# A change to a kernel

A Trainium2 kernel in Tile. Each change is traced through the code before it is run; then its result is given, and at the end why.

## The inputs

From the reference program:

~~~python
D_MODEL = 1024
BATCH = 1
SEQ = 128
DEPTH = 2
DEC_BATCH = 1
DEC_SEQ = 512
PAST_LEN = 128
GRID_W = 64
CONV_W = 512
N_HEADS = 8
HEAD_DIM = 64
ATTN_W = N_HEADS * HEAD_DIM
POOL_W = 512
POOL_SIZES = (2, 4, 8, 16)
POOL_GROUP = POOL_W // len(POOL_SIZES)
N_BRANCH = 3
BRANCH_W = 512
WIN_H_MAX = 8
WIN_W = 16
Q_BLK_W = 16
K_BAND_W = Q_BLK_W + WIN_W
CTX_Q_BLOCK = 128
D_FF = 2816
CONV_K = 3
EPS = 1e-6
IN_W = 3 * CONV_W + 3 * ATTN_W + POOL_W + N_BRANCH * D_MODEL
kernel_name = "hybrid_diffusion_prefix_trunk_step"
F32 = jnp.float32
_drawn_inputs = setup_inputs
def setup_inputs(seed: int = 0) -> dict:
    key = jax.random.key(seed)
    ks = jax.random.split(key, 24)
    nrm = jax.random.normal
    D = D_MODEL
    return {
        "x_prompt": nrm(ks[0], (BATCH, SEQ, D), F32),
        "x_sample": nrm(ks[1], (DEC_BATCH, DEC_SEQ, D), F32),
        "cache_kv": nrm(ks[2], (DEC_BATCH, DEPTH, 2, N_HEADS, PAST_LEN, HEAD_DIM), F32),
        "c": nrm(ks[3], (DEC_BATCH, D), F32),
        "c_ctx": nrm(ks[4], (D,), F32),
        "w_mod": nrm(ks[5], (DEPTH, D, 6 * D), F32) * (0.5 * D ** -0.5),
        "b_mod": nrm(ks[6], (DEPTH, 6 * D), F32) * 0.02,
        "g_norm1": 1.0 + 0.02 * nrm(ks[7], (DEPTH, D), F32),
        "g_norm2": 1.0 + 0.02 * nrm(ks[8], (DEPTH, D), F32),
        "w_in": nrm(ks[9], (DEPTH, D, IN_W), F32) * D ** -0.5,
        "conv_w": nrm(ks[10], (DEPTH, CONV_K, CONV_W), F32) * CONV_K ** -0.5,
        "rpb": nrm(ks[11], (DEPTH, N_HEADS, 2 * WIN_H_MAX - 1, 2 * WIN_W - 1), F32) * 0.1,
        "pool_w": nrm(ks[12], (DEPTH, len(POOL_SIZES), POOL_GROUP, POOL_GROUP), F32) * POOL_GROUP ** -0.5,
        "pool_scale": 1.0 + 0.02 * nrm(ks[13], (DEPTH, POOL_W), F32),
        "w_branch": nrm(ks[14], (DEPTH, N_BRANCH, BRANCH_W, D), F32) * BRANCH_W ** -0.5,
        "w_out": nrm(ks[15], (DEPTH, D, D), F32) * D ** -0.5,
        "ffn_w_up": nrm(ks[16], (DEPTH, D, 2 * D_FF), F32) * D ** -0.5,
        "ffn_conv": nrm(ks[17], (DEPTH, CONV_K, D_FF), F32) * CONV_K ** -0.5,
        "ffn_w_down": nrm(ks[18], (DEPTH, D_FF, D), F32) * D_FF ** -0.5,
        "g_final": 1.0 + 0.02 * nrm(ks[19], (D,), F32),
    }
def setup_inputs(seed=0):
    import zlib
    import numpy as np
    out = dict(_drawn_inputs(seed))
    spreads = {}
    factors = {'cache_kv': 3.418,
     'g_norm1': 2.813,
     'g_norm2': 6.731,
     'rpb': 23.856,
     'pool_scale': 8.0,
     'g_final': 8.174}
    for name, (base, spread) in spreads.items():
        noise = np.random.default_rng([zlib.crc32(name.encode()), seed]).standard_normal(out[name].shape)
        drawn = base * np.exp(spread * noise) if base else spread * noise
        out[name] = __import__('jax').numpy.asarray(drawn.astype(out[name].dtype))
    for name, factor in factors.items():
        out[name] = (out[name] * factor).astype(out[name].dtype)
    return out
~~~

## The kernel

This version passes the check below.

~~~python
from contextlib import ExitStack
import numpy as np
import concourse.bacc as bacc
import concourse.bass as bass
import concourse.tile as tile
from concourse import mybir
from concourse._compat import with_exitstack
from concourse.bass_utils import run_bass_kernel_spmd
F32 = mybir.dt.float32
F32R = mybir.dt.float32r
AF = mybir.ActivationFunctionType
ALU = mybir.AluOpType
P = 128
D = 1024
KD = D // P
L = 2
NLAT = 512
NCTX = 128
N = NLAT + NCTX
HALF = 320
HL = 256
HC = 64
DFF = 2816
KF = DFF // P
EPS = 1e-6
BIG = 1e30
BAND = (0, 8, 24, 32)
VAR = (0, 1, 1, 2)
NTMP = 5
NRAW = 3
NW = 2
NLEAD = 3
SPARE = [(0, 512, ("qk", 10), ("qk", 10)), (512, 1024, ("qk", 10), ("qk", 10))]
KSPARE = (4, 4, 3)
FTAGS = [("yc", 8)] + [("g", 2)] * 2 + [("vm", 9)] * 9 + [("qk", 10)] * 10
VECN = {"b_mod": 48, "g1": 8, "g2": 8, "conv_w": 12, "ffn_conv": 66, "pool_scale": 4, "g_final": 8}
VEC = {}
NVEC = 0
for _name, _n in VECN.items():
    VEC[_name] = NVEC
    NVEC += _n * (1 if _name == "g_final" else 2)
PARTS = ((0, 11), (11, 22))
KSPLIT = (6, 5)
PADW = 644
LAT0, CTX0 = 1, 515
PPW = 672
PLAT0, PCTX0 = 8, 536
def halves(ap, n):
    return ap.rearrange("p (c n) -> p c n", c=2)
@with_exitstack
def hybrid_kernel(ctx: ExitStack, tc: tile.TileContext, a):
    nc = tc.nc
    const = ctx.enter_context(tc.tile_pool(name="const", bufs=1))
    wp = ctx.enter_context(tc.tile_pool(name="wp", bufs=1))
    act = ctx.enter_context(tc.tile_pool(name="act", bufs=1))
    sm = ctx.enter_context(tc.tile_pool(name="sm", bufs=3))
    psm = ctx.enter_context(tc.tile_pool(name="psm", bufs=2, space=bass.MemoryType.PSUM))
    pss = ctx.enter_context(tc.tile_pool(name="pss", bufs=2, space=bass.MemoryType.PSUM))
    dram = ctx.enter_context(tc.tile_pool(name="dram", bufs=1, space=bass.MemoryType.DRAM))
    vecs = const.tile([P, NVEC], F32, name="vecs")
    ident_four = const.tile([P, P + 2], F32, name="ident")
    ident, four = ident_four[:, :P], ident_four[:, P:]
    mask = const.tile([P, 3, 256], F32, name="mask")
    ones = const.tile([P, 1], F32, name="ones")
    nc.vector.memset(ones, 1.0)
    eps = const.tile([P, 1], F32, name="eps")
    nc.vector.memset(eps, EPS)
    def vec(name, l, i, n=1):
        o = VEC[name] + l * VECN[name] + i
        return vecs[:, o:o + n]
    mod = [const.tile([P, 48, 2], F32, name=f"mod{l}") for l in range(L)]
    scale1 = [const.tile([P, 2, 8, 2], F32, name=f"scale1_{l}") for l in range(L)]
    xs = dram.tile([P, KD, N], F32, name="xs")
    count = [0]
    turn = [0]
    mturn = [0]
    busy = [False]
    fturn = [0]
    lows = [None]
    def uid(s):
        count[0] += 1
        return f"{s}_{count[0]}"
    def big(tag, bufs, dt=F32):
        return act.tile([P, N], dt, tag=tag, bufs=bufs, name=uid(tag))
    def tmp(dt=F32, width=N):
        t = act.tile([P, PPW], dt, tag="tmp", bufs=NTMP, name=uid("tmp"))
        return t[:, :width]
    def mmps(own=None):
        mturn[0] += 1
        apart = mturn[0] % 3 == 0 and not busy[0] if own is None else own
        if apart:
            return psm.tile([P, 2, 512], F32, tag="m3", bufs=1, name=uid("m3"))
        return psm.tile([P, 2, 512], F32, tag="mm", name=uid("mm"))
    def smps():
        return pss.tile([P, 512], F32, tag="ps", name=uid("ps"))
    def block(src, n=1024, spare=None):
        raw = wp.tile([P, 1024], F32, tag="raw", bufs=NRAW, name=uid("raw"))
        nc.sync.dma_start(raw[:, :n], src)
        parts = []
        if spare is None:
            hi = wp.tile([P, 1024], F32R, tag="hi", bufs=NW, name=uid("hi"))
            lo = wp.tile([P, 1024], F32R, tag="lo", bufs=NW, name=uid("lo"))
            parts.append((0, n, hi, lo))
        else:
            for c0, c1, th, tl in spare:
                parts.append((c0, c1, big(*th, F32R), big(*tl, F32R)))
        for c0, c1, hi, lo in parts:
            nc.scalar.copy(hi[:, :c1 - c0], raw[:, c0:c1])
            lows[0] = nc.vector.tensor_tensor(lo[:, :c1 - c0], raw[:, c0:c1], hi[:, :c1 - c0].bitcast(F32), ALU.subtract)
        return parts
    def cols(blk, k, w=P):
        for c0, c1, hi, lo in blk:
            if c0 <= k * w < c1:
                return hi[:, k * w - c0:(k + 1) * w - c0], lo[:, k * w - c0:(k + 1) * w - c0]
    def gemm(ps, wts, xt, chunks=(0, 1)):
        n = len(wts)
        def go(k, w, v, first, last):
            for c in chunks:
                nc.tensor.matmul(ps[:, c, :HALF], lhsT=w, rhs=v[:, c * HALF:(c + 1) * HALF], start=first, stop=last)
        for k in range(n):
            go(k, wts[k][0], xt[k][0], k == 0, False)
            go(k, wts[k][0], xt[k][1], False, False)
        for k in range(n):
            go(k, wts[k][1], xt[k][0], False, k == n - 1)
    def split(src, hi, lo):
        nc.scalar.copy(hi, src)
        return nc.vector.tensor_tensor(lo, src, hi.bitcast(F32), ALU.subtract)
    def load_cond():
        out = []
        for name in ("c", "c_ctx"):
            t = act.tile([P, 1152], F32, tag="bm", bufs=2, name=uid("cond"))[:, :D]
            nc.sync.dma_start(t, a[name].to_broadcast([P, D]))
            nc.scalar.activation(t, t, AF.Silu)
            out.append(t)
        return out
    def mod_block(l, i, cond):
        acc = sm.tile([P, 2, 2], F32, tag="macc", name=uid("macc"))
        for hf in range(2):
            turn[0] += 1
            tag, w = (("pt", 768), ("kc", 512), ("pt", 768), ("vca", 512))[turn[0] % 4]
            raw = act.tile([P, w], F32, tag=tag, bufs=2 if tag == "pt" else 1, name=uid("mraw"))[:, :512]
            nc.sync.dma_start(raw, a["w_mod"][l, i, :, hf * 512:(hf + 1) * 512])
            for s in range(2):
                scr = big("yt", 1)
                nc.vector.scalar_tensor_tensor(scr[:, :512], raw, 1.0, cond[s][:, hf * 512:(hf + 1) * 512],
                                               ALU.mult, ALU.mult, accum_out=acc[:, s, hf:hf + 1])
        nc.vector.scalar_tensor_tensor(
            mod[l][:, i, :], acc[:, :, 0], vec("b_mod", l, i), acc[:, :, 1], ALU.add, ALU.add)
    def mod_scale(l, which, k):
        i = (1, 4)[which] * 8 + k
        nc.vector.tensor_scalar(scale1[l][:, which, k, :], mod[l][:, i, :], 1.0,
                                vec(("g1", "g2")[which], l, k), ALU.add, ALU.mult)
    def squares(x, c, n=1):
        acc = None
        for k in range(KD):
            sq = tmp() if n == 2 else act.tile([P, 384], F32, tag="s", bufs=4, name=uid("sq"))[:, :HALF]
            nc.scalar.activation(sq, x[k][:, c * HALF:(c + n) * HALF], AF.Square)
            if acc is None:
                acc = sq
                warm = sm.tile([P, 1], F32, tag="warm", bufs=1, name=uid("warm"))
                nc.scalar.activation(warm, sq[:, 0:1], AF.Sqrt)
            else:
                nc.vector.tensor_tensor(acc, acc, sq, ALU.add)
        return acc
    def rsqrt(st, v, r, t):
        nc.scalar.activation(t, st, AF.Sqrt, bias=eps, scale=1.0 / D)
        nc.vector.tensor_scalar(v, st, 1.0 / D, EPS, ALU.mult, ALU.add)
        nc.vector.reciprocal(r, t)
        nc.vector.scalar_tensor_tensor(t, v, -0.5, r, ALU.mult, ALU.mult)
        nc.vector.tensor_tensor(t, t, r, ALU.mult)
        nc.vector.scalar_tensor_tensor(r, t, 1.5, r, ALU.add, ALU.mult)
    def rstd(x, c, n=1):
        acc = squares(x, c, n)
        st = smps()
        for i in range(n):
            for b, o in enumerate((0, 128, 192)):
                nc.tensor.matmul(st[:, 3 * i + b:3 * i + b + 1], lhsT=acc[:, i * HALF + o:i * HALF + o + P], rhs=ones,
                                 start=True, stop=True)
        v, r, t = (sm.tile([P, 6], F32, tag=f"r{s}", name=uid(f"r{s}"))[:, :3 * n] for s in "vrt")
        rsqrt(st[:, :3 * n], v, r, t)
        out = []
        for i in range(n):
            rb = smps()
            for b, (o, w) in enumerate(((0, 128), (128, 128), (256, 64))):
                nc.tensor.matmul(rb[:, o:o + w], lhsT=r[:, 3 * i + b:3 * i + b + 1].to_broadcast([P, P]),
                                 rhs=ident[:, P - w:], start=True, stop=True)
            out.append(rb)
        return out
    def half_tiles(n=2):
        t = act.tile([P, 768], F32, tag="pt", bufs=2, name=uid("xr"))
        return [t[:, i * HALF:(i + 1) * HALF] for i in range(n)]
    def norm_tile(x, l, which, h, rb, k, c, t, on_pool):
        half = slice(c * HALF, (c + 1) * HALF)
        nc.vector.tensor_tensor(t, rb[:, :HALF], x[k][:, half], ALU.mult)
        sh = mod[l][:, (0, 3)[which] * 8 + k, :]
        sc = scale1[l][:, which, k, :]
        if on_pool:
            nc.gpsimd.tensor_scalar(t[:, :HL], t[:, :HL], sc[:, 0:1], sh[:, 0:1], ALU.mult, ALU.add)
        else:
            nc.scalar.activation(t[:, :HL], t[:, :HL], AF.Identity, bias=sh[:, 0:1], scale=sc[:, 0:1])
        nc.gpsimd.tensor_scalar(t[:, HL:], t[:, HL:], sc[:, 1:2], sh[:, 1:2], ALU.mult, ALU.add)
        split(t, h[k][0][:, half], h[k][1][:, half])
    def norm(x, l, which, h, rb):
        rbs = rb + rstd(x, 1)
        for c in range(2):
            for k in range(KD):
                if k % 2 == 0:
                    ts = half_tiles()
                norm_tile(x, l, which, h, rbs[c], k, c, ts[k % 2], k % 2)
    def pair_tiles(n, tag, bufs):
        return [(big(tag, bufs, F32R), big(tag, bufs, F32R)) for _ in range(n)]
    def lat(t):
        return t.rearrange("p (c n) -> p c n", c=2)[:, :, 0:HL]
    def ctxv(t):
        return t.rearrange("p (c n) -> p c n", c=2)[:, :, HL:HALF]
    def h2(t, w):
        return t.rearrange("p (c n) -> p c n", c=2)
    def proj_in(l, i, h):
        blk = block(a["w_in"][l, i])
        ps = mmps()
        gemm(ps, [cols(blk, k) for k in range(KD)], h)
        return ps
    def lead_block(src, i):
        return block(src(i), spare=SPARE if i >= NW else None)
    def leading(n, src, h):
        pss_ = [mmps() for _ in range(n)]
        blks = [lead_block(src, i) for i in range(n)]
        for c in range(2):
            for b, p in zip(blks, pss_):
                gemm(p, [cols(b, k) for k in range(KD)], h, chunks=(c,))
        return pss_
    def padded():
        t = tmp(width=PADW)
        nc.gpsimd.memset(t[:, 0:1], 0.0)
        nc.gpsimd.memset(t[:, 513:515], 0.0)
        nc.gpsimd.memset(t[:, 643:644], 0.0)
        return t
    def pad_views(t):
        return (h2(t[:, LAT0:LAT0 + NLAT], HL), h2(t[:, CTX0:CTX0 + NCTX], HC))
    def dwconv(t, name, l, i, n):
        acc = tmp(width=PADW)
        w = [vec(name, l, j * n + i) for j in range(3)]
        inner = slice(1, PADW - 1)
        nc.scalar.activation(acc[:, inner], t[:, inner], AF.Copy, scale=w[1])
        nc.vector.scalar_tensor_tensor(acc[:, inner], t[:, 0:PADW - 2], w[0], acc[:, inner], ALU.mult, ALU.add)
        nc.vector.scalar_tensor_tensor(acc[:, inner], t[:, 2:PADW], w[2], acc[:, inner], ALU.mult, ALU.add)
        return acc
    def load_x(src):
        out = []
        for k in range(KD):
            t = big("mx", 8)
            nc.sync.dma_start(t, src[:, k, :])
            out.append(t)
        return out
    def qkv(l, h, first):
        qs, ks = [], []
        def evac_q(ps):
            q = big("qk", 10)
            blocked = q[:, 0:NLAT].rearrange("p (j r i) -> p r j i", j=4, i=16)
            for c in range(2):
                nc.scalar.activation(blocked[:, 4 * c:4 * c + 4],
                                     ps[:, c, 0:HL].rearrange("p (r j i) -> p r j i", j=4, i=16), AF.Copy, scale=-0.125)
            nc.scalar.activation(h2(q[:, NLAT:], HC), ps[:, :, HL:HALF], AF.Copy, scale=-0.125)
            qs.append(q)
        def evac_k(ps):
            t = len(ks)
            kt = big("qk", 10)
            nc.scalar.copy(h2(kt[:, :NLAT], HL), ps[:, :, 0:HL])
            nc.scalar.copy(h2(kt[:, NLAT:], HC), ps[:, :, HL:HALF])
            nc.sync.dma_start(a["o_k"][l, t * P:(t + 1) * P, :], kt[:, NLAT:])
            ks.append(kt)
        for p in first or leading(NLEAD, lambda i: a["w_in"][l, 12 + i], h):
            evac_q(p)
        for t in range(NLEAD, 4):
            evac_q(proj_in(l, 12 + t, h))
        for t in range(4):
            evac_k(proj_in(l, 16 + t, h))
        vps = [mmps() for _ in range(3)]
        for b in range(4):
            blk = block(a["w_v"][l, b])
            for i in range(5):
                o = vps[i // 2][:, i % 2, :]
                tok = slice(i * P, (i + 1) * P)
                for kk in range(2):
                    k = 2 * b + kk
                    wh, wl = cols(blk, kk, 512)
                    xh, xl = h[k]
                    nc.tensor.matmul(o, lhsT=xh[:, tok], rhs=wh, start=(k == 0), stop=False)
                    nc.tensor.matmul(o, lhsT=xh[:, tok], rhs=wl, start=False, stop=False)
                    nc.tensor.matmul(o, lhsT=xl[:, tok], rhs=wh, start=False, stop=(k == KD - 1))
        vn = []
        for i in range(5):
            t = big("mx", 8)
            (nc.scalar.copy if i % 2 else nc.vector.tensor_copy)(t[:, :512], vps[i // 2][:, i % 2, :])
            vn.append(t)
        vb = [[big("vm", 9) for _ in range(2)] for _ in range(4)]
        vc = big("vm", 9)
        nc.sync.dma_start(vc[0:64, :512], vn[2][0:64, :512])
        nc.sync.dma_start(vc[64:128, :512], vn[4][64:128, :512])
        place = ((0, 0), (0, 64), (1, 0), (1, 64), (2, 64), (3, 0), (3, 64), (4, 0))
        for j in range(4):
            for r in range(8):
                ti, po = place[r]
                po += BAND[j]
                nc.sync.dma_start(vb[j][r // 4][(r % 4) * 32:(r % 4) * 32 + 32, :512], vn[ti][po:po + 32, :512])
        nc.sync.dma_start(a["o_v"][l], vc[:, :512])
        return qs, ks, vb, vc
    def softmax(s_ps, w, bias):
        s = act.tile([P, 384], F32, tag="s", bufs=4, name=uid("s"))
        m = sm.tile([P, 1], F32, tag="m", name=uid("m"))
        z = sm.tile([P, 1], F32, tag="z", name=uid("z"))
        if bias is not None:
            nc.vector.tensor_tensor_reduce(s[:, :w], s_ps[:, :w], bias, 1.0, 3e38, ALU.add, ALU.min, accum_out=m)
            src = s[:, :w]
        else:
            nc.vector.tensor_reduce(m, s_ps[:, :w], axis=mybir.AxisListType.X, op=ALU.min)
            src = s_ps[:, :w]
        nc.scalar.activation(s[:, :w], src, AF.Exp, bias=m, scale=-1.0, accum_out=z)
        nc.vector.reciprocal(z, z)
        nc.vector.tensor_scalar(s[:, :w], s[:, :w], z, None, ALU.mult)
        return s
    def attention(l, qs, ks, vb, vc):
        kc = act.tile([P, 512], F32, tag="kc", bufs=1, name=uid("kc"))
        nc.sync.dma_start(kc, a["kc"][l].rearrange("p t n -> p (t n)"))
        vca = act.tile([P, 512], F32, tag="vca", bufs=1, name=uid("vca"))
        nc.sync.dma_start(vca, a["vc"][l])
        ya = []
        todo = []
        def behind(ins):
            if todo:
                with tc.issue_after(ins.ins):
                    todo.pop()()
        def unit(t, j, bms):
            pt = act.tile([P, 768], F32, tag="pt", bufs=2, name=uid("pt")).rearrange("p (b e q) -> p b e q", b=3, e=2)
            sps = mmps(True)
            for e in range(2):
                hs = slice(e * 64, e * 64 + 64)
                kb = ks[t][hs, 0:NLAT].rearrange("p (r w) -> p r w", w=64)[:, :, BAND[j]:BAND[j] + 32]
                nc.tensor.matmul(sps[:, e, 0:256].rearrange("p (r c) -> p r c", c=32),
                                 lhsT=qs[t][hs, j * P:(j + 1) * P], rhs=kb, start=True, stop=True)
            for e in range(2):
                hs = slice(e * 64, e * 64 + 64)
                nc.tensor.matmul(sps[:, e, 256:384], lhsT=qs[t][hs, j * P:(j + 1) * P],
                                 rhs=kc[hs, t * P:(t + 1) * P], start=True, stop=True)
            for e in range(2):
                s = softmax(sps[:, e, :], 384, bms[e][:, VAR[j], :])
                tp = smps()
                for b in range(3):
                    ins = nc.tensor.transpose(tp[:, b * P:(b + 1) * P], s[:, b * P:(b + 1) * P], ident)
                nc.scalar.copy(pt[:, :, e, :], tp[:, :384].rearrange("p (b q) -> p b q", b=3))
                behind(ins)
            def values():
                if j == 0:
                    yts.append(big("yt", 1))
                y = smps()
                for b in range(3):
                    v = vb[j][b] if b < 2 else vca
                    for e in range(2):
                        nc.tensor.matmul(y[e * 64:e * 64 + 64, 0:P], lhsT=v[:, t * P + e * 64:t * P + e * 64 + 64],
                                         rhs=pt[:, b, e, :], start=(b == 0), stop=(b == 2))
                nc.vector.tensor_copy(
                    yts[t].rearrange("p (c n) -> p c n", c=2)[:, :, 0:HL]
                    .rearrange("p c (r w) -> p c r w", w=64)[:, :, :, 16 * j:16 * j + 16],
                    y[:, 0:P].rearrange("p (c r i) -> p c r i", c=2, i=16))
            todo.append(values)
        def context(t):
            pt = act.tile([P, 768], F32, tag="pt", bufs=2, name=uid("pt")).rearrange("p (b e q) -> p b e q", b=3, e=2)
            for e in range(2):
                hs = slice(e * 64, e * 64 + 64)
                sp = smps()
                nc.tensor.matmul(sp[:, 0:P], lhsT=qs[t][hs, NLAT:N], rhs=ks[t][hs, NLAT:N], start=True, stop=True)
                s = softmax(sp, P, None)
                tp = smps()
                ins = nc.tensor.transpose(tp[:, 0:P], s[:, 0:P], ident)
                nc.scalar.copy(pt[:, 0, e, :], tp[:, 0:P])
                behind(ins)
            def values():
                y = smps()
                for e in range(2):
                    nc.tensor.matmul(y[e * 64:e * 64 + 64, 0:P], lhsT=vc[:, t * P + e * 64:t * P + e * 64 + 64],
                                     rhs=pt[:, 0, e, :], start=True, stop=True)
                nc.vector.tensor_copy(ctxv(yts[t]), h2(y[:, 0:P], HC))
                yh, yl = big("qk", 10, F32R), big("qk", 10, F32R)
                split(yts[t], yh, yl)
                ya.append((yh, yl))
            todo.append(values)
        yts = []
        for t in range(4):
            bms = []
            for e in range(2):
                bm = act.tile([P, 1152], F32, tag="bm", bufs=2, name=uid("bm")).rearrange("p (v n) -> p v n", v=3)
                bms.append(bm)
                nc.gpsimd.memset(bm[:, :, 256:384], 0.0)
                nc.sync.dma_start(bm[:, :, 0:256], a["bias"][l, 2 * t + e])
                nc.gpsimd.tensor_tensor(bm[:, :, 0:256], mask, bm[:, :, 0:256], ALU.subtract)
            for j in range(4):
                unit(t, j, bms)
            context(t)
        todo.pop()()
        return ya
    def short_conv(l, t, h):
        if True:
            ps = proj_in(l, 4 + t, h)
            cg = tmp()
            nc.scalar.copy(h2(cg, HALF), ps[:, :, :HALF])
            ps = proj_in(l, 8 + t, h)
            pr = padded()
            for dst, src, g in zip(pad_views(pr), (ps[:, :, 0:HL], ps[:, :, HL:HALF]), (lat(cg), ctxv(cg))):
                nc.vector.tensor_tensor(dst, src, g, ALU.mult)
            cv = dwconv(pr, "conv_w", l, t, 4)
            ps = proj_in(l, t, h)
            y = tmp()
            for dst, src, g in zip((lat(y), ctxv(y)), (ps[:, :, 0:HL], ps[:, :, HL:HALF]), pad_views(cv)):
                nc.vector.tensor_tensor(dst, src, g, ALU.mult)
            yh, yl = big("yc", 8, F32R), big("yc", 8, F32R)
            split(y, yh, yl)
        return yh, yl
    def pool_sums(l, g, h):
        ps = proj_in(l, 24 + g, h)
        pz = tmp(width=PPW)
        nc.gpsimd.memset(pz[:, 0:PLAT0], 0.0)
        nc.gpsimd.memset(pz[:, PLAT0 + NLAT:PCTX0], 0.0)
        nc.gpsimd.memset(pz[:, PCTX0 + NCTX:PPW], 0.0)
        nc.scalar.copy(h2(pz[:, PLAT0:PLAT0 + NLAT], HL), ps[:, :, 0:HL])
        nc.scalar.copy(h2(pz[:, PCTX0:PCTX0 + NCTX], HC), ps[:, :, HL:HALF])
        s, y = tmp(width=PPW), tmp(width=PPW)
        src, step, width = pz, 1, PPW
        for _ in range(g + 1):
            width -= step
            nc.vector.tensor_tensor(s[:, :width], src[:, :width], src[:, step:step + width], ALU.add)
            src, step, s, y = s, step * 2, y, s
        s, y = y, s[:, :N]
        cn = tmp()
        nc.sync.dma_start(cn, a["inv_cnt"][g])
        half = step // 2
        for v, o, n in ((lat, PLAT0, NLAT), (ctxv, PCTX0, NCTX)):
            nc.vector.tensor_tensor(v(y), h2(s[:, o - half:o - half + n], n // 2), v(cn), ALU.mult)
            nc.vector.tensor_tensor(v(y), v(y), h2(pz[:, o:o + n], n // 2), ALU.subtract)
        dh, dl = big("mx", 8, F32R), big("mx", 8, F32R)
        split(y, dh, dl)
        return dh, dl
    def pool_project(l, g, d, pw):
        ps = mmps()
        gemm(ps, [cols(pw, g)], [d])
        y = tmp()
        nc.scalar.activation(h2(y, HALF), ps[:, :, :HALF], AF.Copy, scale=vec("pool_scale", l, g))
        yh, yl = big("vm", 9, F32R), big("vm", 9, F32R)
        split(y, yh, yl)
        return yh, yl
    def aside(ins, side, n):
        with tc.issue_after(ins.ins):
            for f in side[:n]:
                f()
        del side[:n]
    def branch(l, b, h, ys, merged, last=False, side=[]):
        parts = []
        for mp in range(4):
            for mi in range(2):
                m = 2 * mp + mi
                ps = proj_in(l, 28 + 8 * b + m, h)
                if mi == 0:
                    blk = block(a["w_branch"][l, b, mp])
                g = big("g", 2)
                nc.scalar.activation(h2(g, HALF), ps[:, :, :HALF], AF.Sigmoid)
                ps = mmps()
                gemm(ps, [cols(blk, mi * 4 + k) for k in range(4)], ys)
                if b == 0:
                    merged.append(big("mx", 8))
                    ins = nc.vector.tensor_tensor(h2(merged[m], HALF), ps[:, :, :HALF], h2(g, HALF), ALU.mult)
                else:
                    nc.vector.tensor_tensor(h2(g, HALF), ps[:, :, :HALF], h2(g, HALF), ALU.mult)
                    ins = nc.vector.tensor_tensor(merged[m], merged[m], g, ALU.add)
                if last:
                    hi, lo = big("yc", 8, F32R), big("vm", 9, F32R)
                    ins = split(merged[m], hi, lo)
                    parts.append((hi, lo))
                aside(ins, side, 1)
        return parts
    def residual(l, x, ps, m, part, chunks=(0, 1)):
        gt = mod[l][:, part * 8 + m, :]
        lo, hi = chunks[0], chunks[-1] + 1
        xv = h2(x[m], HALF)[:, lo:hi]
        for s, sl in enumerate((slice(0, HL), slice(HL, HALF))):
            ins = nc.vector.scalar_tensor_tensor(xv[:, :, sl], ps[:, lo:hi, sl], gt[:, s:s + 1], xv[:, :, sl],
                                                 ALU.mult, ALU.add)
        return ins
    def project(l, x, get, part, xt, n_last, side=[]):
        for m in range(KD - n_last):
            ps = mmps()
            gemm(ps, get(m), xt)
            aside(residual(l, x, ps, m, part), side, 2)
        if n_last:
            ms = range(KD - n_last, KD)
            blks = {m: get(m, i) for i, m in enumerate(ms)}
            pp = {m: mmps() for m in ms}
            for c in range(2):
                for m in ms:
                    gemm(pp[m], blks[m], xt, chunks=(c,))
                    residual(l, x, pp[m], m, part, chunks=(c,))
                if c == 0:
                    rb = rstd(x, 0)
            return rb
    def ffn_block(src, n=1024):
        fturn[0] += 1
        if fturn[0] % 3:
            return block(src, n)
        y = ("yc", 8)
        return block(src, n, [(0, 512, y, y), (512, n, y, y)])
    def feed_forward(l, x, h):
        lead = leading(NLEAD, lambda i: a["w_up"][l, i], h)
        side = []
        if l + 1 < L:
            cond = load_cond()
            side = mods(l, range(40, 48), cond) + mods(l + 1, range(48), cond)
        for f0, f1 in PARTS:
            gs = []
            for f in range(f0, f1):
                if f < NLEAD:
                    ps = lead[f]
                else:
                    blk = ffn_block(a["w_up"][l, f])
                    ps = mmps()
                    gemm(ps, [cols(blk, k) for k in range(KD)], h)
                u = padded()
                for dst, src in zip(pad_views(u), (ps[:, :, 0:HL], ps[:, :, HL:HALF])):
                    nc.scalar.copy(dst, src)
                cv = dwconv(u, "ffn_conv", l, f, KF)
                nc.scalar.activation(cv[:, 1:PADW - 1], cv[:, 1:PADW - 1], AF.Gelu_apprx_tanh)
                blk = ffn_block(a["w_up"][l, KF + f])
                ps = mmps()
                gemm(ps, [cols(blk, k) for k in range(KD)], h)
                y = tmp()
                for dst, src, g in zip((lat(y), ctxv(y)), (ps[:, :, 0:HL], ps[:, :, HL:HALF]), pad_views(cv)):
                    nc.vector.tensor_tensor(dst, src, g, ALU.mult)
                i = 2 * (f - f0)
                gh, gl = big(*FTAGS[i], F32R), big(*FTAGS[i + 1], F32R)
                ins = split(y, gh, gl)
                gs.append((gh, gl))
                aside(ins, side, 2 if f < f1 - 1 else 0)
            def wdown(m, i=0):
                out = []
                k0 = f0
                spare = iter([("yc", 8)] * 6)
                for n in KSPARE if i else KSPLIT:
                    places = [(0, n * P, next(spare), next(spare))] if i else None
                    src = a["w_down"][l, m, :, k0 * P:(k0 + n) * P]
                    blk = block(src, n * P, places) if f1 == KF and m >= KD - 2 else ffn_block(src, n * P)
                    out += [cols(blk, k) for k in range(n)]
                    k0 += n
                return out
            assert f1 < KF or not side
            rb = project(l, x, wdown, 5, gs, 2 if f1 == KF else 0, side)
        return rb
    def mods(l, idx, cond):
        def do(i):
            def go():
                mod_block(l, i, cond)
                if i // 8 in (1, 4):
                    mod_scale(l, i // 32, i % 8)
            return go
        return [do(i) for i in idx]
    def layer(l, x, rb):
        if l == 0:
            h, first = first_norm(x)
        else:
            first = None
            h = pair_tiles(KD, "h", 16)
            norm(x, l, 0, h, rb)
            for k in range(KD):
                nc.sync.dma_start(xs[:, k, :], x[k])
        qs, ks, vb, vc = qkv(l, h, first)
        ya = attention(l, qs, ks, vb, vc)
        merged = []
        yc, dp = [], []
        busy[0] = True
        for t in range(4):
            dp.append(pool_sums(l, t, h))
            yc.append(short_conv(l, t, h))
        pw = block(a["pool_w"][l], 512)
        yp = [pool_project(l, g, dp[g], pw) for g in range(4)]
        busy[0] = False
        side = []
        if l == 0:
            cond = load_cond()
            side = mods(0, range(16, 40), cond)
        branch(l, 0, h, yc, merged, side=side)
        branch(l, 2, h, yp, merged, side=side)
        mh = branch(l, 1, h, ya, merged, last=True, side=side)
        assert not side
        x = load_x(xs if l else a["x"])
        def wout(m, i=0):
            blk = block(a["w_out"][l, m], spare=SPARE if i >= NW else None)
            return [cols(blk, k) for k in range(KD)]
        rb = project(l, x, wout, 2, mh, NLEAD)
        h = pair_tiles(KD, "h", 16)
        norm(x, l, 1, h, rb)
        return x, feed_forward(l, x, h)
    def first_norm(x):
        rb = act.tile([P, 1152], F32, tag="bm", bufs=2, name=uid("rb"))[:, :N]
        for c, p in enumerate(rstd(x, 0, 2)):
            nc.scalar.copy(rb[:, c * HALF:(c + 1) * HALF], p[:, :HALF])
        h = pair_tiles(KD, "h", 16)
        blks, mm = [], None
        def shifts_scales(g, ps, tp):
            for k in range(KD):
                raw = big(*(("vm", 9) if k % 2 else ("yc", 8)))[:, :512]
                nc.sync.dma_start(raw, a["w_mod0"][g, k])
                j = k % 4 * 32
                mm = nc.tensor.matmul(ps[j:j + 32, :], lhsT=cc[:, k, :], rhs=raw, start=(k < 4), stop=(k >= 4))
            row = tmp(width=512)
            nc.scalar.copy(row, ps)
            for i in range(4):
                nc.tensor.matmul(tp[:, 2 * i:2 * i + 2], lhsT=row[:, i * P:(i + 1) * P], rhs=four, start=True, stop=True)
            for p in (1, 0):
                o = 8 * p + 2 * g
                nc.vector.tensor_tensor(mod[0][:, o:o + 2, :], tp[:, 4 * p:4 * p + 4].rearrange("p (k s) -> p k s", s=2),
                                        vec("b_mod", 0, o, 2).unsqueeze(2).to_broadcast([P, 2, 2]), ALU.add)
            for k in (2 * g, 2 * g + 1):
                mod_scale(0, 0, k)
            return mm
        def tiles(g):
            for k in (2 * g, 2 * g + 1):
                nc.vector.tensor_tensor(x[k], x[k], rb, ALU.mult)
                sh = mod[0][:, k, :]
                sc = scale1[0][:, 0, k, :]
                if k % 2:
                    nc.gpsimd.tensor_scalar(lat(x[k]), lat(x[k]), sc[:, 0:1], sh[:, 0:1], ALU.mult, ALU.add)
                else:
                    nc.scalar.activation(lat(x[k]), lat(x[k]), AF.Identity, bias=sh[:, 0:1], scale=sc[:, 0:1])
                nc.gpsimd.tensor_scalar(ctxv(x[k]), ctxv(x[k]), sc[:, 1:2], sh[:, 1:2], ALU.mult, ALU.add)
                lows[0] = split(x[k], *h[k])
        def lead(g):
            for k in (2 * g, 2 * g + 1):
                for b, p in zip(blks, pss_):
                    hi, lo = cols(b, k)
                    for i, (w, v) in enumerate(((hi, h[k][0]), (hi, h[k][1]), (lo, h[k][0]))):
                        for c in range(2):
                            mm = nc.tensor.matmul(p[:, c, :HALF], lhsT=w, rhs=v[:, c * HALF:(c + 1) * HALF],
                                                  start=k == 0 and i == 0, stop=k == KD - 1 and i == 2)
            return mm
        pair = mmps(True)
        shifts_scales(0, pair[:, 0, :], pair[:, 1, :])
        tiles(0)
        pss_ = [mmps() for _ in range(NLEAD)]
        banks = smps(), smps()
        with tc.issue_after(lows[0].ins):
            for i in range(NLEAD):
                blks.append(lead_block(lambda i: a["w_in"][0, 12 + i], i))
        mm = shifts_scales(1, *banks)
        for g in range(1, 4):
            with tc.issue_after(mm.ins):
                mm = lead(g - 1)
            with tc.issue_after(lows[0].ins):
                tiles(g)
            if g < 3:
                with tc.issue_after(mm.ins):
                    mm = shifts_scales(g + 1, *banks)
        lead(3)
        nc.sync.dma_start(mask, a["mask"])
        return h, pss_
    cc = tmp(width=512)
    nc.vector.memset(cc[:, :256], 0.0)
    cc, cin = cc[:, :256].rearrange("p (k n) -> p k n", n=32), cc[:, 256:272].rearrange("p (k s) -> p k s", s=2)
    nc.sync.dma_start(cin, a["c_cols"])
    nc.scalar.activation(cc[:, :, 0:2], cin, AF.Silu)
    x = load_x(a["x"])
    nc.sync.dma_start(ident_four, a["ident"])
    nc.sync.dma_start(vecs, a["vecs"])
    rb = None
    for l in range(L):
        x, rb = layer(l, x, rb)
    ys = [big("h", 16) for _ in range(KD)]
    rbs = rb + rstd(x, 1)
    for c in range(2):
        half = slice(c * HALF, (c + 1) * HALF)
        for k in range(KD):
            nc.vector.scalar_tensor_tensor(ys[k][:, half], x[k][:, half], vec("g_final", 0, k), rbs[c][:, :HALF],
                                           ALU.mult, ALU.mult)
            nc.sync.dma_start(a["o_y"][:, k, half], ys[k][:, half])
def _blocks(w, n):
    lead, (k, m) = w.shape[:-2], w.shape[-2:]
    w = w.reshape(lead + (k // P, P, m // n, n))
    i = len(lead)
    w = w.transpose(tuple(range(i)) + (i + 2, i + 1, i, i + 3))
    return w.reshape(lead + (m // n, P, k // P * n))
def _vector(v):
    return v.reshape(v.shape[0], -1, P).transpose(0, 2, 1)
def _taps(w):
    return w.reshape(L, 3, -1, P).transpose(0, 3, 1, 2).reshape(L, P, -1)
def _tokens(lat, ctx):
    both = np.concatenate([lat.reshape(2, HL, D), ctx.reshape(2, HC, D)], axis=1).reshape(N, D)
    return both.T.reshape(KD, P, N).transpose(1, 0, 2)
def _window_index():
    j = np.array([0, 1, 3])
    cs = np.clip(j * 16 - 8, 0, 32)
    qc = j[:, None] * 16 + np.arange(16)
    kc = cs[:, None] + np.arange(32)
    start = np.clip(qc - 8, 0, 48)
    valid = (kc[:, None, :] >= start[:, :, None]) & (kc[:, None, :] < start[:, :, None] + 16)
    dc = np.clip(kc[:, None, :] - qc[:, :, None] + 15, 0, 30)
    dr = np.arange(8)[None, :] - np.arange(8)[:, None] + 7
    shape = (8, 16, 3, 8, 32)
    dr = np.broadcast_to(dr[:, None, None, :, None], shape)
    dc = np.broadcast_to(dc.transpose(1, 0, 2)[None, :, :, None, :], shape)
    valid = np.broadcast_to(valid.transpose(1, 0, 2)[None, :, :, None, :], shape)
    return dr.reshape(P, 3, 256), dc.reshape(P, 3, 256), np.where(valid, 0.0, BIG).astype(np.float32).reshape(P, 3, 256)
def _inv_counts():
    out = np.zeros((4, N), np.float32)
    for g, w in enumerate((2, 4, 8, 16)):
        cnt = []
        for n in (NLAT, NCTX):
            t = np.arange(n)
            cnt.append(np.clip(t - w // 2 + w, 0, n) - np.clip(t - w // 2, 0, n))
        inv = [(np.float32(1) / c.astype(np.float32)).reshape(2, -1) for c in cnt]
        out[g] = np.concatenate(inv, axis=1).reshape(N)
    return np.broadcast_to(out[:, None, :], (4, P, N))
def kernel(x_prompt, x_sample, cache_kv, c, c_ctx, w_mod, b_mod, g_norm1, g_norm2, w_in, conv_w, rpb, pool_w,
           pool_scale, w_branch, w_out, ffn_w_up, ffn_conv, ffn_w_down, g_final):
    x_prompt, x_sample, cache_kv, rpb, w_branch = (np.asarray(t) for t in (x_prompt, x_sample, cache_kv, rpb, w_branch))
    w_in = np.asarray(w_in)
    dr, dc, mask = _window_index()
    v0 = 3 * 512 + 2 * 512
    ins = {
        "x": _tokens(x_sample[0], x_prompt[0]),
        "c": np.asarray(c).reshape(1, D),
        "c_ctx": np.asarray(c_ctx).reshape(1, D),
        "w_mod": np.asarray(w_mod).transpose(0, 2, 1).reshape(L, 48, P, D),
        "w_mod0": np.asarray(w_mod)[0, :, :2 * D].reshape(KD, P, 2, 4, 256).transpose(3, 0, 1, 2, 4).reshape(4, KD, P, 512),
        "c_cols": np.stack([np.asarray(c).reshape(KD, P).T, np.asarray(c_ctx).reshape(KD, P).T], axis=2),
        "vecs": np.concatenate(
            list(_vector(np.asarray(b_mod))) + list(_vector(np.asarray(g_norm1))) + list(_vector(np.asarray(g_norm2)))
            + list(_taps(np.asarray(conv_w))) + list(_taps(np.asarray(ffn_conv))) + list(_vector(np.asarray(pool_scale)))
            + [_vector(np.asarray(g_final).reshape(1, D))[0]], axis=1),
        "w_in": _blocks(w_in, P),
        "w_v": w_in[:, :, v0:v0 + 512].reshape(L, 4, 2, P, 512).transpose(0, 1, 3, 2, 4).reshape(L, 4, P, 1024),
        "w_branch": _blocks(w_branch, P).reshape(L, 3, 4, 2, P, 512).transpose(0, 1, 2, 4, 3, 5).reshape(L, 3, 4, P, 1024),
        "w_out": _blocks(np.asarray(w_out), P),
        "w_up": _blocks(np.asarray(ffn_w_up), P),
        "w_down": _blocks(np.asarray(ffn_w_down), P),
        "pool_w": np.asarray(pool_w).transpose(0, 2, 1, 3).reshape(L, P, 512),
        "kc": cache_kv[0, :, 0].transpose(0, 1, 3, 2).reshape(L, 4, P, P).transpose(0, 2, 1, 3),
        "vc": cache_kv[0, :, 1].transpose(0, 2, 1, 3).reshape(L, P, 512),
        "bias": rpb[:, :, dr, dc],
        "mask": mask,
        "inv_cnt": _inv_counts(),
        "ident": np.concatenate([np.eye(P), np.tile(np.eye(32)[:, :2], (4, 1))], axis=1).astype(np.float32),
    }
    outs = {"o_y": (P, KD, N), "o_k": (L, 512, P), "o_v": (L, P, 512)}
    nc = bacc.Bacc("TRN2", target_bir_lowering=False, num_devices=1)
    arrays, aps = {}, {}
    for name, v in ins.items():
        v = np.ascontiguousarray(v)
        arrays["in_" + name] = v
        aps[name] = nc.dram_tensor("in_" + name, v.shape, mybir.dt.from_np(v.dtype), kind="ExternalInput").ap()
    for name, shape in outs.items():
        aps[name] = nc.dram_tensor(name, shape, F32, kind="ExternalOutput").ap()
    with tile.TileContext(nc) as tc:
        hybrid_kernel(tc, aps)
    r = run_bass_kernel_spmd(nc, [arrays], core_ids=[0]).results[0]
    y = r["o_y"].transpose(2, 1, 0).reshape(2, HALF, D)
    y_sample = np.ascontiguousarray(y[:, :HL]).reshape(1, NLAT, D)
    y_prompt = np.ascontiguousarray(y[:, HL:]).reshape(1, NCTX, D)
    k = r["o_k"].reshape(L, 8, 64, NCTX).transpose(0, 1, 3, 2)
    v = r["o_v"].reshape(L, NCTX, 8, 64).transpose(0, 2, 1, 3)
    kv = np.ascontiguousarray(np.stack([k, v], axis=1))[None]
    return y_prompt, y_sample, kv
~~~

## The check

Each version is built for the chip and then run in the instruction-level simulator with its race detector on. The run must end, and the outputs must be finite and agree with the reference within bounds. A version can fail by a data race, a semaphore race, a deadlock, NaN or inf, wrong values, a read of memory that it has not written, or a refusal by the build. The simulator fills memory that was never written with NaN and refuses most reads of bytes that still belong to an earlier tile. Tile gives a tile its slot at its first write; tiles of one tag take their slots in the order in which the code first writes them, while other ready work may be reordered; a deadlock over slots is found when the kernel is built. The race detector takes semaphore waits and drains, with what follows from them, as order. Queue order serves between TensorE's matmuls and transposes, except in the row-tile case below; on another engine it does not order a compute instruction's write after an earlier compute instruction's read, whatever the distance. It also counts as data races, when nothing orders them, two engines on one PSUM bank and 32-partition quadrant, reads included; two matmuls from different row tiles of one tiling mode into one bank and quadrant; and two Pool instructions in which different Q7 cores both read or both write the same 16 partitions, the cores being counted from each operand's start partition. A wait on an engine's compute instruction covers its earlier compute instructions. Most reads of SBUF or PSUM bytes last written under another tensor's name are refused, padding included.

## Change 1, to the kernel above

~~~diff
--- before.py
+++ after.py
@@ -452,9 +452,11 @@
             for f in side[:n]:
                 f()
         del side[:n]
-    def branch(l, b, h, ys, merged, last=False, side=[]):
+    def branch(l, b, h, ys, merged, last=False, side=[], between=None):
         parts = []
         for mp in range(4):
+            if between:
+                between(mp)
             for mi in range(2):
                 m = 2 * mp + mi
                 ps = proj_in(l, 28 + 8 * b + m, h)
@@ -576,14 +578,14 @@
         for t in range(4):
             dp.append(pool_sums(l, t, h))
             yc.append(short_conv(l, t, h))
-        pw = block(a["pool_w"][l], 512)
-        yp = [pool_project(l, g, dp[g], pw) for g in range(4)]
+        pw = block(a["pool_w"][l], 512, SPARE[:1])
+        yp = []
         busy[0] = False
         side = []
         if l == 0:
             cond = load_cond()
             side = mods(0, range(16, 40), cond)
-        branch(l, 0, h, yc, merged, side=side)
+        branch(l, 0, h, yc, merged, side=side, between=lambda g: yp.append(pool_project(l, g, dp[g], pw)))
         branch(l, 2, h, yp, merged, side=side)
         mh = branch(l, 1, h, ya, merged, last=True, side=side)
         assert not side
~~~

### Trace

1. Hunks in order.
 - `branch` gains `between=None`, called as `between(mp)` at the top of each of four `mp` trips.
 - `pw` is built with `SPARE[:1]`, so its hi and lo parts move from tags `hi`/`lo` (2 each) to tag `qk` (10).
 - `yp` starts empty, and `busy[0] = False` now precedes the four `pool_project` calls, so their PSUM tiles may be `m3`.
 - Branch 0 receives a lambda that appends one `pool_project` per trip. Tags affected: `qk`, `mx` (8), `vm` (9), `tmp` (5), `mm`/`m3`.

2. Operands of `pw`. `SPARE[:1]` is `[(0, 512, ("qk", 10), ("qk", 10))]`. `block` makes two F32R tiles of [128, 640] and writes `hi[:, :512]` from `raw[:, 0:512]`, then `lo[:, :512]`. The DMA fills `raw[:, :512]` first. `cols(pw, g)` with g = 0, 2, 3 gives columns 0:128, 256:384, 384:512, all inside the written part. Columns 512:640 are never read. `raw` is consumed by both instructions, so it frees normally. Every byte has its writer under its own name.

3. Are there two free `qk` slots? The four `ya` pairs hold 8 until branch 1. The eight `qs`/`ks` tiles have their last reads in `attention`: `context(3)` for t = 3, plus the unit matmuls. All `ya` first writes precede `pw` in the code, the last in the final `todo.pop()()`. After them the tag has 8 held and 2 free, exactly what `pw` needs. Does anything ask for `qk` before `pw` dies? Branches, `mod_block` and `load_cond` use `g`, `mx`, `yc`, `vm`, `pt`, `kc`, `vca`, `yt` and `bm`. The next request is `wout` at i = 2, four tiles, after branch 1 has finished with `ya`. The `pw` raw buffer may wait for attention to end, but attention takes no `raw`. No cycle here.

4. `mx` is the tighter tag. `pool_sums` leaves 4 pairs, all 8 slots. Formerly all were read before `merged` began; now they overlap.
 - mp = 0: `pool_project(0)` reads `dp[0]` in its six matmuls; 2 slots free; `merged[0]` and `merged[1]` take them.
 - mp = 1: `dp[1]` is read; `merged[2]`, `merged[3]` follow.
 - mp = 3: `dp[3]` is read; `merged[6]`, `merged[7]` follow.
 Would a `merged` tile ever be needed before its pair is read? No: `between(mp)` stands above the `mi` loop, and the projection needs no `merged` value. Occupancy stays at 8, and each new tile waits only for earlier work.

5. `vm`. `vb` (8) and `vc` (1) end with attention. `yp` takes 8 in the same relative order, 2 per trip. Branch 2 reads all four pairs, and all four calls are traced before it begins, so `ys` has length 4. Branch 1 then asks for eight `lo` tiles in `vm`; the ninth slot serves first, the others follow branch 2's reads. `yc` is untouched during branch 0 except by reads.

6. `tmp` and weights. `pool_project` takes one `tmp`, read by `split` and released. Its weights no longer occupy `hi`/`lo`, so the two-slot pattern of a held `w_branch` block plus the following `proj_in` block is undisturbed. That was the danger of holding `pw` across the branch, and the spare places close it.

7. PSUM. With `busy[0]` false, every third `mmps()` is `m3`. Each projection tile is read by its ScalarE activation and not held across later requests. `mm` has 2×2 banks, `m3` 2, `pss` 2: 8 banks as before. Does the count shift the later `mturn` phase? Four calls are merely moved; after branch 0 the total is the same, and three consecutive calls always include one multiple of 3. Accumulation: `gemm` with n = 1 starts with `k == 0` on the first hi product and stops on the lo product, per bank, so no foreign group shares it; the Trainium skill's PSUM page warns about two groups open in one bank, and two live tiles never share one.

8. `aside`. Side work is pinned behind the merge instruction on VectorE. Branch 0 uses 8 items, branches 2 and 1 8 each: 24 = `range(16, 40)`, so `assert not side` holds. Side items read no `mx`, `qk` or `vm` tile and do not depend on a later projection, so no reverse edge forms. Layer 1 has an empty `side` and the same trips.

9. Values: `pool_project` gets the same `dp[g]`, column block and scale, and appends in order 0 to 3. Engines and dtypes are as for the `qk` spares elsewhere. The riskiest new access is `merged[m]` written into a slot of `dp`; it is closed by `between(mp)` preceding `merged.append(big("mx", 8))`, two slots freed per two taken. The `qk` count closes at 8 + 2 = 10. The forecast is a pass.

Verdict before the run: it passes the check (chance of passing: 93 in 100).

### Result

The version passed the check.

## Why change 1 passed

A near version deadlocked:

~~~text
DeadlockException: Deadlock detected!
Tile hi_2339_13876 (needed by I-13878, InstTensorCopy from kernel.py::108) is waiting for a slot of tag 'hi' of pool 'wp' (bufs=2); all of that tag's slots are held by hi_2322_13767, hi_2333_13841.
Tile raw_2359_14061 (needed by I-14062, InstDMACopy from kernel.py::98) is waiting for a slot of tag 'raw' of pool 'wp' (bufs=3); all of that tag's slots are held by raw_2338_13874, raw_2349_13971, raw_2353_14026.
If the tiles on a line above must be live at the same time, raise bufs= for their tag or give some of them another tag.
  line 759, in kernel: with tile.TileContext(nc) as tc:
~~~

From that version to this one:

~~~diff
--- before.py
+++ after.py
@@ -579,5 +579,5 @@
             dp.append(pool_sums(l, t, h))
             yc.append(short_conv(l, t, h))
-        pw = block(a["pool_w"][l], 512)
+        pw = block(a["pool_w"][l], 512, SPARE[:1])
         yp = []
         busy[0] = False
~~~

The weak place is the weight tag `hi`, with `NW = 2` slots. Once `pool_project` runs inside branch 0, `pw` lives until the `mp = 3` call. The `w_branch` block must also live until the second `mi` gemm, and the second `proj_in` needs a block of its own: three.

The near version kept `pw` in `hi`. Counting `uid` calls back from the message, `hi_2322` is `pw`, `hi_2333` the first `w_branch` block and `hi_2339` the second `proj_in` block. No `uid` falls to side work between them, so this is layer 1.

Order in `mm` decides when that is fatal. In layer 1 the first `pool_project` is `mmps` call 208. Calls 211 (`proj_in`) and 212 (the gemm that frees `w_branch`) are both `mm`, so 212 waits behind 211. The `mp = 2` projection, call 218, is `mm` too, so `pw` stays held. In layer 0 the first call is 45, and every such place has an `m3` tile that lets the work past. The stuck `raw` line follows from the same wait.

`block(a["pool_w"][l], 512, SPARE[:1])` puts `pw` in two `qk` slots. `ya` holds eight of ten, and nothing in the branches asks for `qk`. The rule behind it is stated in the check: tiles of one tag are first written in the order in which the code writes them.

On a chip. No chip run of this version is shown, and a pass in the simulator leaves that open.

The trace in hindsight. The forecast was right. Step 6 decided it: "the two-slot pattern of a held `w_branch` block plus the following `proj_in` block is undisturbed". The near version's message shows that pattern broken: `pw` and the `w_branch` block hold both slots, and the `proj_in` block waits for a third. Step 3 supplies the other half, 8 + 2 = 10 in `qk`, and recounts correctly, as do the `mx` pairs in step 4 and the 24 side items in step 8. The pass settles the doubts about `qk`, `mx` and `vm` slots for the build. Step 6 did not work out which `mm`/`m3` phase makes the shortage fatal; the verdict did not need it. No step rests on left-out lines.

To carry over. When a weight block is made to live across a loop that already keeps one block while loading another, count the live blocks against the tag's `bufs`. If a spare tag takes it, check that its free slots stay unrequested until the block's last read.
